# A change to a kernel

A Trainium2 kernel in Tile for eight cores. Each change is traced through the code before it is run; then its result is given, and at the end why.

## The inputs

From the reference program:

~~~python
D_MODEL = 1024
BATCH = 1
SEQ = 1024
DEPTH = 1
PLE_DIM = 256
EPS = 1e-6
GMLP_WIDTH = 1024
GMLP_GROUPS = 4
GMLP_GROUP_DIM = GMLP_WIDTH // GMLP_GROUPS
GMLP_CHUNK = 128
HGRN_HEADS = 8
HGRN_KEY_DIM = 128
HGRN_VAL_DIM = 128
HGRN_FORGET_WIDTH = HGRN_HEADS * HGRN_KEY_DIM
HGRN_WIDTH = HGRN_HEADS * HGRN_VAL_DIM
HGRN_CHUNK = 32
COL_SIZES = (GMLP_WIDTH, GMLP_WIDTH, GMLP_WIDTH, HGRN_FORGET_WIDTH, HGRN_FORGET_WIDTH, HGRN_WIDTH, HGRN_WIDTH, D_MODEL, D_MODEL)
IN_COLS = sum(COL_SIZES)
SPLIT_POINTS = tuple(int(c) for c in np.cumsum(COL_SIZES)[:-1])
kernel_name = "hybrid_gmlp_hgrn2_gated_block"
_first_inputs = setup_float32
_narrow_inputs = setup_float32
~~~

The reference program's inputs, by name, type and shape, before any split over the cores:

~~~text
x: bfloat16 [1, 1024, 1024]
p: bfloat16 [1, 1, 1024, 256]
w_in: bfloat16 [1, 1024, 9216]
gmlp_ln_g: bfloat16 [1, 1024]
gmlp_ln_b: bfloat16 [1, 1024]
gmlp_w_s: bfloat16 [1, 4, 128, 128]
gmlp_b_s: bfloat16 [1, 4, 128]
hgrn_lb_logits: bfloat16 [2, 1024]
hgrn_norm_g: bfloat16 [1, 8, 128]
w_branch_a: bfloat16 [1, 1024, 1024]
w_branch_b: bfloat16 [1, 1024, 1024]
w_out: bfloat16 [1, 1024, 1024]
g_pre: bfloat16 [1, 1024]
g_post: bfloat16 [1, 1024]
w_ple: bfloat16 [1, 256, 1024]
w_ple_gate: bfloat16 [1, 1024, 1024]
b_ple_gate: bfloat16 [1, 1024]
g_ple: bfloat16 [1, 1024]
~~~

## The kernel

This version passes the check below.

~~~python
from concourse import mybir, bass
import concourse.tile as tile
from concourse.libnrt import get_dma_mask_from_physical, logical_to_physical_core_id, PhysicalAddress
BF = mybir.dt.bfloat16
F16 = mybir.dt.float16
F32 = mybir.dt.float32
ACT = mybir.ActivationFunctionType
OP = mybir.AluOpType
AX = ("core_a", "core_b", "hbm")
EPS = 1e-6
FLOOR = 1e-4
POOL = mybir.EngineType.Pool
def input_shard_spec():
    return {
        "x": (None, AX, None),
        "gmlp_ln_g": (None, AX),
        "gmlp_ln_b": (None, AX),
        "gmlp_w_s": (None, ("core_a", "core_b"), None, None),
        "gmlp_b_s": (None, ("core_a", "core_b"), None),
        "hgrn_lb_logits": (None, AX),
        "hgrn_norm_g": (None, AX, None),
    }
def kernel(tc, ins, outs):
    nc = tc.nc
    out = outs[0]
    G = [list(range(8))]
    V, S, P, T, Y = nc.vector, nc.scalar, nc.gpsimd, nc.tensor, nc.sync
    x = ins["x"][0]
    win = ins["w_in"][0].rearrange("(k p) c -> p k c", p=128)
    with (
        tc.sbuf_pool(name="sb", bufs=1) as sb,
        tc.sbuf_pool(name="wk", bufs=2) as wk,
        tc.psum_pool(name="psA", bufs=1) as psA,
        tc.psum_pool(name="psB", bufs=4) as psB,
        tc.psum_pool(name="psC", bufs=3) as psC,
    ):
        def st(shape, dt=BF, name=None, tag=None):
            return sb.tile(shape, dt, name=name, tag=tag or name)
        def wt(shape, dt, name, tag):
            return wk.tile(shape, dt, name=name, tag=tag)
        def pa(shape, dt, name):
            return psA.tile(shape, dt, name=name, tag="a")
        def pb(shape, dt, name):
            return psB.tile(shape, dt, name=name, tag="b")
        def pc(shape, dt, name):
            return psC.tile(shape, dt, name=name, tag="c")
        hT = st([128, 8, 8, 128], BF, "hT")
        r_st = st([128, 8, 16], F32, "r_st")
        r_g = [st([128, 8, 2, 64], F16, f"r_g{w}") for w in range(2)]
        r_ya = [st([128, 8, 64], BF, f"r_ya{w}") for w in range(2)]
        r_ob = [st([128, 8, 64], BF, f"r_ob{w}") for w in range(2)]
        xo = st([128, 1024], BF, "xo")
        r_out = st([128, 8, 1024], BF, "r_out")
        coll = tc.collective(
            replica_groups=G,
            shared_outs=[hT[:], r_st[:], r_g[0][:], r_g[1][:], r_ya[0][:], r_ya[1][:], r_ob[0][:], r_ob[1][:], xo[:], r_out[:]],
            sems=11,
        )
        with coll as cc, tc.manual_schedule():
            xm = st([128, 1024], BF, "xm")
            Y.dma_start(out=xm[:, 0:512], in_=x[:, 0:512])
            S.dma_start(out=xm[:, 512:1024], in_=x[:, 512:1024])
            w = {}
            S.preload_act_table_set("exp_and_others")
            def load_w(name, col, width=128):
                w[name] = st([128, 8, width], BF, "w_" + name)
                Y.dma_start(out=w[name][:], in_=win[:, :, bass.ds(spid * width + col * 1024, width)])
            def cload(shape, src, name, dt=BF, eng=Y):
                t = st(shape, dt, name)
                eng.dma_start(out=t[:], in_=src)
                return t
            gpr = cload([8, 128], ins["g_pre"][0].rearrange("(k p) -> k p", p=128), "gpr", eng=S)
            lbl = cload([128, 2], ins["hgrn_lb_logits"].rearrange("a p -> p a"), "lbl", eng=S)
            zz = st([128, 512], BF, "zz")
            V.memset(zz[:].bitcast(F32), 0.0)
            def warm(widths):
                for n in widths:
                    wps = pc([128, 512], F32, "warm")
                    T.matmul(wps[:, 0:n], zz[:, 0:128], zz[:, 0:n], start=True, stop=True)
            warm([512] * 7)
            nh = st([128, 8], F32, "nh")
            P.memset(nh[:], -0.5)
            ident = st([128, 128], BF, "ident")
            P.memset(ident[:], 1.0)
            P.affine_select(out=ident[:], in_=ident[:], pattern=[[-1, 128]], compare_op=OP.is_equal,
                            fill=0.0, base=0, channel_multiplier=1)
            msk = st([128, 128], BF, "msk")
            P.memset(msk[:], 1.0)
            P.affine_select(out=msk[:], in_=msk[:], pattern=[[1, 128]], compare_op=OP.is_ge,
                            fill=0.0, base=0, channel_multiplier=-1)
            P.memset(msk[0:64, 64:128], 0.0)
            tril = st([128, 128], BF, "tril")
            P.memset(tril[:], 1.0)
            P.affine_select(out=tril[:], in_=tril[:], pattern=[[-1, 128]], compare_op=OP.is_ge,
                            fill=0.0, base=0, channel_multiplier=1)
            def rsq(ap):
                P.tensor_tensor(ap, ap, nh[0:ap.shape[0], 0:ap.shape[-1]], OP.pow)
            ones = st([128, 128], BF, "ones")
            V.memset(ones[:], 1.0)
            onesd = st([128, 128], BF, "onesd")
            V.memset(onesd[:], 1.0 / 128.0)
            ones32 = st([128, 128], F32, "ones32")
            V.memset(ones32[:], 1.0)
            spid = nc.sync.partition_id()
            load_w("f", 4)
            load_w("inp", 5)
            ws = cload([128, 128], ins["gmlp_w_s"][0, 0], "ws")
            po = st([128, 256], BF, "po")
            for wv in range(2):
                Y.dma_start(out=po[wv * 64:(wv + 1) * 64, :], in_=ins["p"][0, 0, bass.ds(spid * 64 + wv * 512, 64), :])
            mine = st([128, 8, 128], BF, "mine")
            ssx = st([128, 6], F32, "ssx")
            junk = wt([128, 512], BF, "junk", "qt")
            junk2 = wt([128, 512], BF, "junk2", "za")
            tpg = pa([128, 8], BF, "tpg")
            T.transpose(tpg[:], gpr[:], ident[0:8, 0:8])
            warm([512] * 1)
            for n in range(2):
                c0 = n * 512
                S.activation(junk[:, n * 256:(n + 1) * 256], xm[:, c0:c0 + 256], ACT.Square, scale=1.0 / 32.0,
                             accum_out=ssx[:, n:n + 1])
                V.scalar_tensor_tensor(junk2[:, n * 256:(n + 1) * 256], xm[:, c0 + 256:c0 + 512], 1.0 / 1024.0,
                                       xm[:, c0 + 256:c0 + 512], OP.mult, OP.mult, accum_out=ssx[:, 2 + n:3 + n])
            V.scalar_tensor_tensor(ssx[:, 4:5], ssx[:, 0:1], EPS, ssx[:, 2:3], OP.add, OP.add)
            rx = st([128, 1], F32, "rx")
            V.scalar_tensor_tensor(rx[:], ssx[:, 1:2], ssx[:, 3:4], ssx[:, 4:5], OP.add, OP.add)
            rsq(rx[:])
            gpre = st([128, 8], F32, "gpre")
            V.tensor_copy(gpre[:], tpg[:])
            dgx = st([128, 128], BF, "dgx")
            V.tensor_scalar(dgx[:], ident[:], rx[:], None, OP.mult)
            for n in range(4):
                if n == 0:
                    tps = [pool_([128, 128], F32, "tp0") for pool_ in (pc, pb)]
                else:
                    tp = pc([128, 2, 128], F32, "tp")
                for k in range(2):
                    T.matmul(tps[k][:] if n == 0 else tp[:, k, :], xm[:, (n * 2 + k) * 128:(n * 2 + k + 1) * 128], dgx[:], start=True, stop=True)
                if n == 0:
                    S.activation(mine[:, 1, :], tps[1][:], ACT.Copy, scale=gpre[:, 1:2])
                    V.tensor_scalar(mine[:, 0, :], tps[0][:], gpre[:, 0:1], None, OP.mult)
                else:
                    V.tensor_tensor(mine[:, n * 2:n * 2 + 2, :], tp[:],
                                    gpre[:, n * 2:n * 2 + 2].unsqueeze(2).to_broadcast((128, 2, 128)), OP.mult)
                inc = cc.remote_dma_broadcast_einops(
                    hT[:, :, n * 2:n * 2 + 2, :].rearrange("p r k t -> p r (k t)"),
                    mine[:, n * 2:n * 2 + 2, :].rearrange("p k t -> p (k t)"),
                    remote_sem=cc.sems[7 + n], repeat="R p f -> S p R f")
            kalls = [st([128, 9, 512], BF, f"kall{hf}") for hf in range(2)]
            for ka in kalls:
                P.memset(ka[:, 1:8, :].rearrange("p i c -> p (i c)").bitcast(F32), 0.0)
            pid = nc.partition_id()
            for arm in tc.SwitchCoreId([POOL], n=128):
                me = arm.logical % 8
                base = arm.logical - me
                ph = [logical_to_physical_core_id(base + r, node_id_4=0, trn_type="TRN2") for r in range(8)]
                half = slice((me // 4) * 64, (me // 4) * 64 + 64)
                for i in range(2):
                    to = (me % 4) * 2 + i
                    ad = PhysicalAddress.from_phys(ph[to])
                    cc.remote_dma(xo[half, :], xm[i * 64:(i + 1) * 64, :], remote_sem=cc.sems[5], pid=ad.pnc,
                                  routing_id=ad.rid, dma_engine_mask=get_dma_mask_from_physical(ph[me], ph[to]))
                n_x = sum(bin(get_dma_mask_from_physical(ph[r], ph[me])).count("1") for r in (me // 2, 4 + me // 2))
                cc.wait_inc(cc.sems[5], n_x, acquire=[xo[:]])
            for n in range(4):
                cc.wait_inc(cc.sems[7 + n], inc, acquire=[hT[:, :, n * 2:n * 2 + 2, :]])
            warm([512] * 3)
            wm = st([128, 128], BF, "wm")
            V.tensor_tensor(wm[:], ws[:], tril[:], OP.mult)
            tpw = pa([128, 128], BF, "tpw")
            T.transpose(tpw[:], wm[:], ident[:])
            wT = st([128, 128], BF, "wT")
            S.copy(wT[:], tpw[:])
            pT = st([128, 2, 128], BF, "pT")
            tpp = pb([128, 2, 128], BF, "tpp")
            for k in range(2):
                T.transpose(tpp[:, k, :], po[:, k * 128:(k + 1) * 128], ident[:])
            S.copy(pT[:], tpp[:])
            warm([512] * 3)
            w["v"] = st([128, 8, 128], BF, "w_v")
            V.tensor_copy(w["v"][:, 0, 0:1], mine[:, 7, 0:1])
            Y.dma_start(out=w["v"][:], in_=win[:, :, bass.ds(spid * 128 + 1024, 128)])
            hg = cload([128, 1], ins["hgrn_norm_g"].rearrange("a h p -> p (a h)"), "hg")
            lng = cload([128, 1], ins["gmlp_ln_g"].rearrange("a p -> p a"), "lng")
            lnb_b = cload([128, 128], ins["gmlp_ln_b"][0:1, :].to_broadcast((128, 128)), "lnb_b")
            bs_b = cload([128, 128], ins["gmlp_b_s"][0, 0:1, :].to_broadcast((128, 128)), "bs_b")
            load_w("u", 0)
            load_w("q", 3)
            load_w("zb", 6)
            load_w("za", 2)
            load_w("gate", 7, 256)
            gpostT = cload([128, 8], ins["g_post"][0].rearrange("(k p) -> p k", p=128), "gpostT")
            gpleT = cload([128, 8], ins["g_ple"][0].rearrange("(k p) -> p k", p=128), "gpleT")
            def wfull(name, kk_):
                src = ins[name][0]
                t = st([128, kk_, 1024], BF, name)
                for k in range(kk_):
                    Y.dma_start(out=t[:, k, :], in_=src[k * 128:(k + 1) * 128, :])
                return [t[:, k, :] for k in range(kk_)]
            wpl = wfull("w_ple", 2)
            wba = wfull("w_branch_a", 8)
            wbb = wfull("w_branch_b", 8)
            vbd = st([128, 8, 2, 128], BF, "vbd")
            V.memset(vbd[:].rearrange("p a b c -> p (a b c)").bitcast(F32), 0.0)
            d1 = st([128, 1024], F32, "d1")
            V.memset(d1[:], 0.0)
            ld = st([128, 8], F32, "ld")
            V.tensor_tensor(ld[:, 0:1], lbl[:, 0:1], lbl[:, 1:2], OP.subtract)
            S.activation(ld[:, 1:2], ld[:, 0:1], ACT.Tanh, scale=0.5)
            V.tensor_scalar(ld[:, 2:3], ld[:, 1:2], -0.25, 0.25, OP.mult, OP.add)
            V.tensor_scalar(ld[:, 3:4], ld[:, 1:2], 0.25, 0.75, OP.mult, OP.add)
            qs = 128.0 ** -0.5
            V.tensor_scalar(ld[:, 4:5], ld[:, 2:3], -qs, None, OP.mult)
            V.tensor_scalar(ld[:, 5:6], ld[:, 2:3], qs, None, OP.mult)
            Bc, Ac, nBs, Cs = ld[:, 2:3], ld[:, 3:4], ld[:, 4:5], ld[:, 5:6]
            def hs_(hf):
                return slice(hf * 512, (hf + 1) * 512)
            def hTw(k, hf):
                return hT[:, hf * 4:hf * 4 + 4, k, :]
            def proj_T(wt_, hf, mid=None, at=4):
                ps = pb([128, 512], F32, "pj")
                o3 = ps[:].rearrange("p (r t) -> p r t", r=4)
                for k in range(8):
                    if isinstance(mid, dict):
                        if k in mid:
                            mid[k]()
                    elif k == at and mid is not None:
                        mid()
                    T.matmul(o3, wt_[:, k, :], hTw(k, hf), start=(k == 0), stop=(k == 7))
                return ps
            def proj_tok(wt_, hf):
                ps = pb([128, 4, 128], F32, "pt")
                for i in range(4):
                    for k in range(8):
                        T.matmul(ps[:, i, :], hT[:, hf * 4 + i, k, :], wt_[:, k, :], start=(k == 0), stop=(k == 7))
                return ps
            kk = st([128, 1024], BF, "kk")
            Pc = st([128, 1024], F32, "Pc")
            iP = st([128, 1024], BF, "iP")
            CI = st([128, 128], F32, "CI")
            CE = st([128, 128], F32, "CE")
            cz = st([128, 128], F32, "cz")
            cd = st([128, 128], F32, "cd")
            V.memset(cd[:], 0.0)
            V.memset(CE[:].rearrange("p (c j) -> p c j", j=8)[:, :, 0:1], 1.0)
            vg = st([128, 8, 128], BF, "vg")
            s_st = st([128, 16], F32, "s_st")
            gu = st([128, 1024], BF, "gu")
            Sst = [st([128, 128], F32, "S0", tag="S0")]
            V.memset(Sst[0][:], 0.0)
            def f_kk(hf, th):
                S.activation(kk[:, hs_(hf)], th[:], ACT.Identity, scale=nBs, bias=Cs)
            def f_act(hf, ps):
                th = wt([128, 512], F32, "th", "th")
                S.activation(th[:], ps[:], ACT.Tanh, scale=0.5)
                return th
            def f_chain(hf, th):
                hs = hs_(hf)
                Fg = wt([128, 512], F32, "Fg", "Fg")
                if hf == 0:
                    V.tensor_scalar(Fg[:], th[:], Bc, Ac, OP.mult, OP.add)
                else:
                    S.activation(Fg[:], th[:], ACT.Identity, scale=Bc, bias=Ac)
                V.tensor_scalar(Fg[:], Fg[:], FLOOR, None, OP.max)
                f8 = Fg[:].rearrange("p (b r) -> p b r", r=8)
                d8 = d1[:, hs].rearrange("p (b r) -> p b r", r=8)
                V.tensor_copy(d8[:, :, 0:1], f8[:, :, 0:1])
                V.memset(f8[:, :, 0:1], 0.0)
                V.tensor_tensor_scan(Pc[:, hs], Fg[:], d1[:, hs], 0.0, OP.mult, OP.add)
            def c_ops():
                Bt = Pc[:].rearrange("p (b r) -> p b r", r=8)[:, :, 7]
                z8 = cz[:].rearrange("p (c j) -> p c j", j=8)
                c8 = cd[:].rearrange("p (c j) -> p c j", j=8)
                yield V.tensor_copy(cz[:], Bt)
                yield V.tensor_copy(c8[:, :, 0:1], z8[:, :, 0:1])
                yield V.memset(z8[:, :, 0:1], 0.0)
                yield V.tensor_tensor_scan(CI[:], cz[:], cd[:], 0.0, OP.mult, OP.add)
                yield V.tensor_copy(CE[:].rearrange("p (c j) -> p c j", j=8)[:, :, 1:8],
                                    CI[:].rearrange("p (c j) -> p c j", j=8)[:, :, 0:7])
            def inp_copy(hf, ps):
                S.copy(vbd[0:64, hf * 4:hf * 4 + 4, 0, :], ps[0:64, :, :])
                S.copy(vbd[64:128, hf * 4:hf * 4 + 4, 1, :], ps[64:128, :, :])
            def v_act(hf, ps):
                for i in range(4):
                    ii = hf * 4 + i
                    S.activation(vg[:, ii, :], ps[:, i, :], ACT.Gelu, accum_out=s_st[:, ii:ii + 1])
            def v_sq(hf):
                for i in range(4):
                    ii = hf * 4 + i
                    jk = wt([128, 128], BF, "jkv", "jkv")
                    V.scalar_tensor_tensor(jk[:], vg[:, ii, :], 1.0, vg[:, ii, :], OP.mult, OP.mult,
                                           accum_out=s_st[:, 8 + ii:9 + ii])
            q8 = st([128, 1024], BF, "q8")
            qp = st([128, 1024], BF, "qp")
            sc_sb = st([128, 1024], BF, "sc_sb")
            kT = st([128, 8, 128], BF, "kT")
            zb = st([128, 1024], BF, "zb")
            Sb = []
            def k_chain(hf, levels):
                hs = hs_(hf)
                ka = kalls[hf]
                B4 = Pc[:, hs].rearrange("p (c j r) -> p c j r", j=8, r=8)[:, :, :, 7]
                kb4 = ka[:, 0, :].rearrange("p (c j r) -> p c j r", j=8, r=8)
                for i in levels:
                    if i == 0:
                        V.tensor_tensor(ka[:, 0, :], iP[:, hs], kk[:, hs], OP.mult)
                        for j in range(1, 8):
                            cur = ka[:, j, :].rearrange("p (c j r) -> p c j r", j=8, r=8)
                            P.tensor_copy(cur[:, :, j, :], kb4[:, :, j, :])
                        continue
                    prev = ka[:, i - 1, :].rearrange("p (c j r) -> p c j r", j=8, r=8)
                    cur = ka[:, i, :].rearrange("p (c j r) -> p c j r", j=8, r=8)
                    V.tensor_tensor(cur[:, :, 0:i, :].rearrange("p c j r -> p c (j r)"),
                                    prev[:, :, 0:i, :].rearrange("p c j r -> p c (j r)"),
                                    B4[:, :, i - 1:i].to_broadcast((128, 8, 8 * i)), OP.mult)
            def h_kT(hf):
                tp = pa([128, 4, 128], BF, "tpk")
                for g in range(4):
                    T.transpose(tp[:, g, :], kalls[hf][:, 8, g * 128:(g + 1) * 128], ident[:])
                if hf == 0:
                    V.tensor_copy(kT[:, 0:4, :], tp[:])
                else:
                    S.copy(kT[:, 4:8, :], tp[:])
            def h_up(hf):
                ups = []
                for gp in range(2):
                    up = pc([128, 2, 256], F32, "up")
                    for g in range(2):
                        gg = hf * 4 + gp * 2 + g
                        T.matmul(up[:, g, :], kT[:, gg, :], vbd[:, gg, :, :], start=True, stop=True)
                    ups.append(up)
                return ups
            def h_state(hf, ups, c):
                ci = hf * 8 + c
                Sb.append(st([128, 128], BF, f"Sb{ci}", tag=f"Sb{ci % 8}"))
                S.copy(Sb[ci][:], Sst[ci][:])
                Sst.append(st([128, 128], F32, f"S{ci + 1}", tag=f"S{(ci + 1) % 4}"))
                V.scalar_tensor_tensor(Sst[ci + 1][:], Sst[ci][:], CI[:, ci * 8 + 7:ci * 8 + 8],
                                       ups[c // 4][:, (c // 2) % 2, (c % 2) * 128:(c % 2 + 1) * 128], OP.mult, OP.add)
            def h_q_act(hf, ps):
                qt = wt([128, 512], BF, "qt", "qt")
                S.activation(qt[:], ps[:], ACT.Silu)
                return qt
            def h_q(hf, qt):
                hs = hs_(hf)
                V.tensor_tensor(q8[:, hs], qt[:], Pc[:, hs], OP.mult)
                V.tensor_tensor(qp[:, hs].rearrange("p (b r) -> p b r", r=8),
                                q8[:, hs].rearrange("p (b r) -> p b r", r=8),
                                CE[:, hf * 64:(hf + 1) * 64].unsqueeze(2).to_broadcast((128, 64, 8)), OP.mult)
            def h_score(hf):
                sc = pc([128, 512], F32, "sc")
                for g in range(4):
                    t0 = g * 128
                    q4 = q8[:, hf * 512 + t0:hf * 512 + t0 + 128].rearrange("p (c j r) -> p c j r", j=8, r=8)
                    o4 = sc[:, t0:t0 + 128].rearrange("p (c j r) -> p c j r", j=8, r=8)
                    for i in range(8):
                        T.matmul(o4[:, :, i, :], kalls[hf][:, i, t0:t0 + 128], q4[:, :, i, :], start=True, stop=True)
                return sc
            def h_mask(hf, sc):
                V.tensor_tensor(sc_sb[:, hs_(hf)].rearrange("p (g t) -> p g t", t=128),
                                sc[:].rearrange("p (g t) -> p g t", t=128),
                                msk[:].unsqueeze(1).to_broadcast((128, 4, 128)), OP.mult)
            def h_out(hf):
                op = pc([128, 512], F32, "op")
                for g in range(4):
                    gg = hf * 4 + g
                    for c in range(2):
                        ci = gg * 2 + c
                        lc = g * 128 + c * 64
                        tt = slice(hf * 512 + lc, hf * 512 + lc + 64)
                        T.matmul(op[:, lc:lc + 64], vbd[:, gg, c, :], sc_sb[:, tt], start=True, stop=False)
                        T.matmul(op[:, lc:lc + 64], Sb[ci][:], qp[:, tt], start=False, stop=True)
                osq = wt([128, 512], BF, "osq", "sq")
                S.activation(osq[:], op[:], ACT.Square)
                return op, osq
            def h_ss(hf, osq):
                ss = pa([128, 4], F32, "ss")
                for g in range(4):
                    T.matmul(ss[:, g:g + 1], osq[:, g * 128:(g + 1) * 128], ones[:, 0:1], start=True, stop=True)
                return ss
            def h_rs4(ss):
                rs4 = wt([128, 4], F32, "rs4", "rs4")
                V.tensor_scalar(rs4[:], ss[:], 1.0 / 128, EPS, OP.mult, OP.add)
                rsq(rs4[:])
                return rs4
            def h_t1(hf, op):
                t1 = wt([128, 512], F32, "t1", "th")
                V.scalar_tensor_tensor(t1[:], op[:], hg[:], zb[:, hs_(hf)], OP.mult, OP.mult)
                return t1
            def h_dg(rs4):
                dg = wt([128, 512], BF, "dg", "dg")
                for g in range(4):
                    V.tensor_scalar(dg[:, g * 128:(g + 1) * 128], ident[:], rs4[:, g:g + 1], None, OP.mult)
                return dg
            def h_rs(dg):
                rs = pa([128, 512], F32, "rs")
                T.matmul(rs[:], ones[:], dg[:], start=True, stop=True)
                return rs
            def h_ob(hf, t1, rs):
                V.tensor_tensor(zb[:, hs_(hf)], t1[:], rs[:], OP.mult)
            def h_send(hf):
                return cc.remote_dma_broadcast_einops(r_ob[hf][:], zb[:, hs_(hf)].rearrange("p (s f) -> p s f", s=8),
                                                      remote_sem=cc.sems[1 + hf], rearrange="R p S f -> S p R f")
            tg_st = [st([128, 8, 2, 64], F16, f"tgs{wv}") for wv in range(2)]
            def gate_half(hf, i, mid=None, at=4):
                pg = proj_T(w["gate"][:, :, i * 128:(i + 1) * 128], hf, mid, at)
                S.activation(tg_st[hf][:, :, i, :], pg[:].rearrange("p (s f) -> p s f", f=64), ACT.Tanh, scale=0.5)
            def gate_send(hf):
                return cc.remote_dma_broadcast_einops(
                    r_g[hf][:].rearrange("p r i f -> p r (i f)"), tg_st[hf][:].rearrange("p s i f -> p s (i f)"),
                    remote_sem=cc.sems[(1, 3)[hf]], rearrange="R p S f -> S p R f")
            def gmlp_b(wT):
                bwp = pa([128, 128], F32, "bwp")
                T.matmul(bwp[:], lnb_b[:], wT[:], start=True, stop=False)
                T.matmul(bwp[:], onesd[:], bs_b[:], start=False, stop=True)
                bw = st([128, 128], F32, "bw")
                S.copy(bw[:], bwp[:])
                return bw
            mu = st([128, 8], F32, "mu")
            va = st([128, 8], F32, "va")
            nmr = st([128, 8], F32, "nmr")
            def gmlp_stats():
                lst = st([128, 16], F32, "lst")
                V.tensor_reduce(lst[:], r_st[:].rearrange("p r f -> p f r"), mybir.AxisListType.X, OP.add)
                V.tensor_scalar(mu[:], lst[:, 0:8], 1.0 / 1024, None, OP.mult)
                msq = st([128, 8], F32, "msq")
                V.tensor_tensor(msq[:], mu[:], mu[:], OP.mult)
                V.scalar_tensor_tensor(va[:], lst[:, 8:16], 1.0 / 1024, msq[:], OP.mult, OP.subtract)
                V.tensor_scalar(va[:], va[:], 0.0, EPS, OP.max, OP.add)
                rsq(va[:])
            def gmlp_vn(hf):
                for i in range(hf * 4, hf * 4 + 4):
                    if hf == 0:
                        V.tensor_scalar(vg[:, i, :], vg[:, i, :], mu[:, i:i + 1], va[:, i:i + 1], OP.subtract, OP.mult)
                        continue
                    S.activation(vg[:, i, :], vg[:, i, :], ACT.Identity, scale=va[:, i:i + 1], bias=nmr[:, i:i + 1])
            def za_act(hf, pz):
                za = wt([128, 512], BF, "za", "za")
                S.activation(za[:], pz[:], ACT.Silu)
                return za
            def za_mul(hf, za):
                V.tensor_tensor(gu[:, hs_(hf)], gu[:, hs_(hf)], za[:], OP.mult)
            def gmlp_mm(hf, wT):
                gp = pc([128, 4, 128], F32, "gp")
                for n in range(4):
                    T.matmul(gp[:, n, :], vg[:, hf * 4 + n, :], wT[:], start=True, stop=True)
                return gp
            def gmlp_out(hf, gp, bw):
                hs = hs_(hf)
                gt = wt([128, 4, 128], BF, "gt", "sq")
                V.scalar_tensor_tensor(gt[:], gp[:], lng[:], bw[:].unsqueeze(1).to_broadcast((128, 4, 128)), OP.mult, OP.add)
                V.tensor_tensor(gu[:, hs], gt[:].rearrange("p n t -> p (n t)"), gu[:, hs], OP.mult)
            def gmlp_send(hf):
                hs = hs_(hf)
                return cc.remote_dma_broadcast_einops(r_ya[hf][:], gu[:, hs].rearrange("p (s f) -> p s f", s=8),
                                                      remote_sem=cc.sems[1 + hf], rearrange="R p S f -> S p R f")
            xoT = st([128, 8, 128], BF, "xoT")
            def own_T():
                tpx = pa([128, 8, 128], BF, "tpx")
                for k in range(8):
                    T.transpose(tpx[:, k, :], xo[:, k * 128:(k + 1) * 128], ident[:])
                S.copy(xoT[:], tpx[:])
            fps = [pb([128, 512], F32, f"fps{hf}") for hf in range(2)]
            ip0 = pb([128, 4, 128], F32, "pt")
            pair = [[(i, k) for i in range(4) for k in (2 * p_, 2 * p_ + 1)] for p_ in range(4)]
            IPO = (pair[0], pair[1], pair[2][:4], pair[2][4:] + pair[3])
            for kp in range(4):
                for hf in range(2):
                    for k in (2 * kp, 2 * kp + 1):
                        T.matmul(fps[hf][:].rearrange("p (r t) -> p r t", r=4), w["f"][:, k, :], hTw(k, hf),
                                 start=(k == 0), stop=(k == 7))
                for i, k in IPO[kp]:
                        T.matmul(ip0[:, i, :], hT[:, i, k, :], w["inp"][:, k, :], start=(k == 0 and i == 0), stop=(k == 7 and i == 3))
            th0 = f_act(0, fps[0])
            th1 = f_act(1, fps[1])
            f_chain(0, th0)
            f_chain(1, th1)
            f_kk(0, th0)
            S.preload_act_table_set("natural_log_exp_and_others")
            def inv_P(hf):
                S.activation(d1[:, hs_(hf)], Pc[:, hs_(hf)], ACT.Ln)
                S.activation(iP[:, hs_(hf)], d1[:, hs_(hf)], ACT.Exp, scale=-1.0)
            inv_P(0)
            ip1 = proj_tok(w["inp"], 1)
            inp_copy(0, ip0)
            inv_P(1)
            inp_copy(1, ip1)
            f_kk(1, th1)
            S.preload_act_table_set("gelu_and_others")
            fill = c_ops()
            for lv in range(9):
                k_chain(0, range(lv, lv + 1))
                next(fill, None)
            v0 = proj_tok(w["v"], 0)
            v1 = proj_tok(w["v"], 1)
            u0 = proj_T(w["u"], 0)
            box = {}
            def mid_up0():
                box["up0"] = h_up(0)
            u1 = proj_T(w["u"], 1, {5: lambda: h_kT(0)})
            v_act(0, v0)
            v_act(1, v1)
            S.activation(gu[:, 0:512], u0[:], ACT.Gelu)
            S.activation(gu[:, 512:1024], u1[:], ACT.Gelu)
            S.preload_act_table_set("silu_and_others")
            k_chain(1, range(0, 4))
            pq0 = proj_T(w["q"], 0, {2: mid_up0})
            ups0 = box["up0"]
            for c in range(2):
                h_state(0, ups0, c)
                k_chain(1, range(4 + c, 5 + c))
            qt0 = h_q_act(0, pq0)
            for c in range(2, 4):
                h_state(0, ups0, c)
                k_chain(1, range(4 + c, 5 + c))
            h_q(0, qt0)
            def mid_b():
                box["bw"] = gmlp_b(wT)
            pq1 = proj_T(w["q"], 1, {6: mid_b})
            bw = box["bw"]
            for c in range(4, 8):
                h_state(0, ups0, c)
            sc0 = h_score(0)
            k_chain(1, range(8, 9))
            qt1 = h_q_act(1, pq1)
            h_mask(0, sc0)
            pz0 = proj_T(w["zb"], 0)
            S.activation(zb[:, 0:512], pz0[:], ACT.Silu)
            h_q(1, qt1)
            own_T()
            op0, osq0 = h_out(0)
            v_sq(0)
            v_sq(1)
            inc_st = cc.remote_dma_broadcast_einops(r_st[:], s_st[:], remote_sem=cc.sems[0], repeat="R p f -> S p R f")
            def mid_ss0():
                box["ss0"] = h_ss(0, osq0)
            pz1 = proj_T(w["zb"], 1, {3: lambda: h_kT(1), 7: mid_ss0})
            t10 = h_t1(0, op0)
            rs40 = h_rs4(box["ss0"])
            S.activation(zb[:, 512:1024], pz1[:], ACT.Silu)
            ups1 = h_up(1)
            sc1 = h_score(1)
            for c in range(0, 3):
                h_state(1, ups1, c)
            dg0 = h_dg(rs40)
            def mid_rs0():
                box["rs0"] = h_rs(dg0)
            pza0 = proj_T(w["za"], 0, mid_rs0)
            h_state(1, ups1, 3)
            h_mask(1, sc1)
            h_state(1, ups1, 4)
            h_ob(0, t10, box["rs0"])
            inc_ob = h_send(0)
            for c in range(5, 8):
                h_state(1, ups1, c)
            cc.wait_inc(cc.sems[0], inc_st, acquire=[r_st[:]])
            gmlp_stats()
            za0 = za_act(0, pza0)
            pza1 = proj_T(w["za"], 1)
            op1, osq1 = h_out(1)
            za1 = za_act(1, pza1)
            t11 = h_t1(1, op1)
            za_mul(0, za0)
            def mid_ss1():
                box["ss1"] = h_ss(1, osq1)
            def mid_rs1():
                box["rs1"] = h_rs(dg1)
            gate_half(0, 0, mid_ss1)
            rs41 = h_rs4(box["ss1"])
            V.scalar_tensor_tensor(nmr[:], mu[:], -1.0, va[:], OP.mult, OP.mult)
            gmlp_vn(0)
            dg1 = h_dg(rs41)
            gmlp_vn(1)
            gate_half(0, 1)
            gp0 = gmlp_mm(0, wT)
            inc_g = gate_send(0)
            gmlp_out(0, gp0, bw)
            inc_ya = gmlp_send(0)
            gate_half(1, 0, mid_rs1, 2)
            gp1 = gmlp_mm(1, wT)
            h_ob(1, t11, box["rs1"])
            inc_ob = h_send(1)
            za_mul(1, za1)
            gmlp_out(1, gp1, bw)
            inc_ya = gmlp_send(1)
            gate_half(1, 1)
            inc_g = gate_send(1)
            cc.wait_inc(cc.sems[1], inc_ob + inc_ya + inc_g, acquire=[r_ob[0][:], r_ya[0][:], r_g[0][:]])
            cc.wait_inc(cc.sems[2], inc_ob + inc_ya, acquire=[r_ob[1][:], r_ya[1][:]])
            cc.wait_inc(cc.sems[3], inc_g, acquire=[r_g[1][:]])
            wo = []
            for k, n in enumerate(("f", "inp", "v", "u", "q", "zb", "za", "gate")):
                wo.append(st([128, 1024], BF, f"wo{k}", tag="w_" + n))
                Y.dma_start(out=wo[k][:], in_=ins["w_out"][0, k * 128:(k + 1) * 128, :])
            bpg = st([128, 1024], BF, "bpg", tag="kk")
            Y.dma_start(out=bpg[:], in_=ins["b_ple_gate"][0:1, :].to_broadcast((128, 1024)))
            wg_t = st([128, 8, 8, 128], BF, "wg", tag="hT")
            wg = [wg_t[:, k, :, :].rearrange("p a b -> p (a b)") for k in range(8)]
            for k in range(8):
                Y.dma_start(out=wg[k], in_=ins["w_ple_gate"][0, k * 128:(k + 1) * 128, :])
            def mm1(ps, wt_, rhs, js, ks, bias=None, stop=True, first=True):
                for i, j in enumerate(js):
                    o = ps[:, j % ps.shape[1], :]
                    if bias is not None:
                        T.matmul(o, bias[:, j * 128:(j + 1) * 128], onesd[:, 0:64], start=(i == 0 and first), stop=False)
                    for k in ks:
                        T.matmul(o, wt_[k][:, j * 128:(j + 1) * 128], rhs[:, k, :], start=False,
                                 stop=(stop and k == 7 and j == js[-1]))
            def mm64(ps, wt_, rhs, js, bias=None):
                for j in js:
                    o = ps[:, j % ps.shape[1], :]
                    if bias is not None:
                        T.matmul(o, bias[:, j * 128:(j + 1) * 128], onesd[:, 0:64], start=True, stop=False)
                    for k in range(8):
                        T.matmul(o, wt_[k][:, j * 128:(j + 1) * 128], rhs[:, k, :],
                                 start=(k == 0 and bias is None), stop=(k == 7))
            J = range(8)
            sqh = st([128, 5, 64], BF, "sqh")
            P.memset(sqh[:, 4, :], 0.0)
            sqb = st([128, 9, 64], BF, "sqb")
            P.memset(sqb[:, 8, :], 0.0)
            def p64(name):
                return pb([128, 8, 64], F32, name)
            def h64(name):
                return [pb([128, 4, 64], F32, f"{name}{h}") for h in range(2)]
            def g16(wv):
                return r_g[wv][:].rearrange("p r i f -> p (r i) f")
            HJ = (slice(0, 4), slice(4, 8))
            def jr(h):
                return range(h * 4, h * 4 + 4)
            def stage_a1(wv):
                pya = p64("pya")
                mm64(pya, wba, r_ya[wv], J)
                ma = wt([128, 8, 64], BF, "ma", "qt")
                V.scalar_tensor_tensor(ma[:], g16(wv)[:, 0:8, :], 1.0, pya[:], OP.add, OP.mult)
                return ma
            def a2_tiles():
                return (h64("pyb"), wt([128, 8, 64], BF, "mb", "za"), wt([128, 8, 64], BF, "mg", "dg"))
            def a2_post(wv, ma, tiles, h, mid=None):
                pyb, mb, mg = tiles
                js = HJ[h]
                V.scalar_tensor_tensor(mb[:, js, :], g16(wv)[:, 8 + h * 4:12 + h * 4, :], 1.0, pyb[h][:], OP.add, OP.mult)
                if mid is not None:
                    mid()
                V.tensor_tensor(mg[:, js, :], ma[:, js, :], mb[:, js, :], OP.add)
            def b_tiles(wv):
                return (sqb if wv else wt([128, 8, 64], BF, "sq", "sq")), wt([128, 8, 64], F32, "og", "Fg")
            def b_sq(t, pout, h):
                js = HJ[h]
                S.activation(t[0][:, js, :], pout[h][:], ACT.Square, scale=0.5 / 32.0)
            def b_og(t, pout, h):
                V.tensor_tensor(t[1][:, HJ[h], :], pout[h][:], gpostT[:, HJ[h]].unsqueeze(2).to_broadcast((128, 4, 64)), OP.mult)
            def ssum(sq, n, js=range(8), ss=None):
                if ss is None:
                    ss = pa([128, 1], F32, "ss" + n)
                for j in js:
                    T.matmul(ss[:], sq[:, j:j + 2, :].rearrange("p j t -> p (j t)"), ones[:, 0:1],
                             start=(j == js[0]), stop=(j == js[-1]))
                return ss
            def b_r(wv, ss):
                rr = wt([128, 1], F32, "rr", "rr")
                V.tensor_scalar(rr[:], ss[:], 4.0, 4.0 * EPS, OP.mult, OP.add)
                rsq(rr[:])
                return rr
            def b_d(rr):
                d64 = wt([128, 64], F32, "d64", "d64")
                V.tensor_scalar(d64[:], ident[:, 0:64], rr[:], None, OP.mult)
                return d64
            def b_R(d64):
                R = pa([128, 64], F32, "R")
                T.matmul(R[:], ones32[:], d64[:], start=True, stop=True)
                return R
            def pv(t, js):
                h = js.start // 4
                return t[:, js.start - 4 * h:js.stop - 4 * h, h, :]
            def b_x1(wv, og, R, ogb, x1T, parts):
                for js in parts:
                    b_og_r(wv, og, R, ogb, js)
                    b_add(wv, ogb, x1T, js)
            def b_og_r(wv, og, R, ogb, js):
                V.tensor_tensor(ogb[:, js, :], og[:, js, :],
                                R[:].unsqueeze(1).to_broadcast((128, js.stop - js.start, 64)), OP.mult)
            def b_add(wv, ogb, x1T, js):
                V.tensor_tensor(pv(x1T, js), ogb[:, js, :], xoT[:, js, wv * 64:(wv + 1) * 64], OP.add)
            def x1_tiles():
                return wt([128, 8, 64], BF, "ogb", "sq"), wt([128, 4, 2, 64], BF, "x1T", "x1T")
            sq2s = [st([128, 9, 64], BF, f"sq2{wv}") for wv in range(2)]
            def c_tiles(wv):
                return (wt([128, 8, 64], BF, "tg", "tg"), wt([128, 4, 2, 64], BF, "eg", "eg"), sq2s[wv],
                        wt([128, 4, 2, 64], BF, "egg", "egg"))
            class KV:
                def __init__(self, t):
                    self.t = t
                def __getitem__(self, ix):
                    k = ix[1]
                    return self.t[:, k % 4, k // 4, :]
            QJ = (slice(0, 4), slice(4, 6), slice(6, 8))
            def c_tanh(t, pg, h, J_=HJ):
                S.activation(t[0][:, J_[h], :], pg[h][:], ACT.Sigmoid)
            def c_eg(wv, t, js):
                V.tensor_tensor(pv(t[1], js), t[0][:, js, :], eh[:, js, wv * 64:(wv + 1) * 64], OP.mult)
            def c_egg(wv, t, js, eng=P):
                eng.tensor_tensor(pv(t[3], js), pv(t[1], js), gpb[:, js, :], OP.mult)
            def c_sq(t, js, dup=True):
                S.activation(t[2][:, js, :], pv(t[1], js), ACT.Square, scale=1.0 / 32.0)
                if js.start == 0 and dup:
                    S.activation(t[2][:, 8, :], t[1][:, 0, 0, :], ACT.Square, scale=1.0 / 32.0)
            def c_sq_v(t, js):
                V.scalar_tensor_tensor(t[2][:, js, :], pv(t[1], js), 1.0 / 1024.0, pv(t[1], js), OP.mult, OP.mult)
            def tr(t, pool, n):
                ps = pool([128, 4, 128], F32, n)
                for j in range(4):
                    T.matmul(ps[:, j, :], t[:, j, :, :].rearrange("p h t -> p (h t)"), ident[:], start=True, stop=True)
                return ps[:].rearrange("p j c -> p (j c)")
            eps_c = st([128, 1], F32, "eps_c")
            P.memset(eps_c[:], EPS)
            def c_rs(ss):
                r2 = wt([128, 1], F32, "r2", "r2")
                S.activation(r2[:], ss[:], ACT.Sqrt, bias=eps_c[:])
                V.reciprocal(r2[:], r2[:])
                return r2
            def c_r(ss):
                r2 = wt([128, 1], F32, "r2", "r2")
                V.tensor_scalar(r2[:], ss[:], EPS, None, OP.add)
                rsq(r2[:])
                return r2
            OS = ((7, 8, 9, 10), (0, 5, 4, 6))
            fos = [st([128, 512], BF, f"fo{wv}") for wv in range(2)]
            def c_fo(wv, pe, r2, x1k, n):
                cs = slice(n * 256, (n + 1) * 256)
                V.scalar_tensor_tensor(fos[wv][:, cs], pe[:, cs], r2[:], x1k[:, cs], OP.mult, OP.add)
            def gather():
                for arm in tc.SwitchCoreId([POOL], n=128):
                    me = arm.logical % 8
                    base = arm.logical - me
                    ph = [logical_to_physical_core_id(base + r, node_id_4=0, trn_type="TRN2") for r in range(8)]
                    pa0 = PhysicalAddress.from_phys(ph[0])
                    mask = get_dma_mask_from_physical(ph[me], ph[0])
                    n = sum(bin(get_dma_mask_from_physical(ph[r], ph[0])).count("1") for r in range(1, 8))
                    for wv, h in [(wv, h) for wv in range(2) for h in OH]:
                        cs = slice(h * 256, (h + 1) * 256)
                        sem = cc.sems[OS[wv][h]]
                        if me:
                            cc.remote_dma(r_out[wv * 64:(wv + 1) * 64, me, cs], fos[wv][(h // 2) * 64:(h // 2) * 64 + 64, (h % 2) * 256:(h % 2) * 256 + 256], remote_sem=sem,
                                          pid=pa0.pnc, routing_id=pa0.rid, dma_engine_mask=mask)
                        else:
                            cc.wait_inc(sem, n, acquire=[r_out[wv * 64:(wv + 1) * 64, 1:8, cs]])
            OH = (0, 2, 1, 3)
            def self_store(eng, wv):
                eng.dma_start(out=out[0, wv * 512:wv * 512 + 64, :].rearrange("p (h c) -> h p c", h=2), in_=fos[wv][:])
            def store(wv):
                dst = out[0, wv * 512:(wv + 1) * 512, :].rearrange("(r p) d -> p r d", p=64)
                for h in OH:
                    cs = slice(h * 256, (h + 1) * 256)
                    (P if h < 2 else Y).dma_start(out=dst[:, 1:, cs], in_=r_out[wv * 64:(wv + 1) * 64, 1:, cs])
            eh = st([128, 8, 128], BF, "eh")
            def e_proj(ns):
                for n in ns:
                    ep = pc([128, 4, 128], F32, "ep")
                    for j in range(4):
                        c0 = (n * 4 + j) * 128
                        for k in range(2):
                            T.matmul(ep[:, j, :], wpl[k][:, c0:c0 + 128], pT[:, k, :], start=(k == 0), stop=(k == 1))
                    ns = slice(n * 4, n * 4 + 4)
                    S.copy(eh[:, ns, :], ep[:])
            S.preload_act_table_set("sigmoid_and_others")
            gpb = st([128, 8, 64], BF, "gpb")
            P.tensor_copy(gpb[:], gpleT[:].unsqueeze(2).to_broadcast((128, 8, 64)))
            ma0 = stage_a1(0)
            tx = (p64("pyb0"), wt([128, 8, 64], BF, "mb", "za"), wt([128, 8, 64], BF, "mg", "dg"))
            mm64(tx[0], wbb, r_ob[0], J)
            V.scalar_tensor_tensor(tx[1][:], g16(0)[:, 8:16, :], 1.0, tx[0][:], OP.add, OP.mult)
            V.tensor_tensor(tx[2][:], ma0[:], tx[1][:], OP.add)
            mg0 = tx[2]
            ma1 = stage_a1(1)
            po0 = h64("po0")
            tb0 = b_tiles(0)
            for h in range(2):
                mm64(po0[h], wo, mg0, jr(h))
                b_sq(tb0, po0, h)
                b_og(tb0, po0, h)
            ta = a2_tiles()
            P.tensor_tensor(sqh[:, 0:4, :], tb0[0][:, 0:4, :], tb0[0][:, 4:8, :], OP.add)
            mm64(ta[0][0], wbb, r_ob[1], jr(0))
            a2_post(1, ma1, ta, 0)
            mm64(ta[0][1], wbb, r_ob[1], range(4, 6))
            ss0 = ssum(sqh, "0", range(4))
            rr0 = b_r(0, ss0)
            mm64(ta[0][1], wbb, r_ob[1], range(6, 8))
            box["d"] = None
            a2_post(1, ma1, ta, 1, lambda: box.update(d=b_d(rr0)))
            d640 = box["d"]
            mg1 = ta[2]
            e_proj((0,))
            e_proj((1,))
            po1 = h64("po1")
            tb1 = b_tiles(1)
            R0 = b_R(d640)
            ogb0, x1t0 = x1_tiles()
            b_x1(0, tb0[1], R0, ogb0, x1t0, HJ)
            x1T0 = KV(x1t0)
            mm64(po1[0], wo, mg1, range(0, 4))
            b_sq(tb1, po1, 0)
            b_og(tb1, po1, 0)
            mm64(po1[1], wo, mg1, jr(1))
            b_sq(tb1, po1, 1)
            b_og(tb1, po1, 1)
            pg0 = [pb([128, 4, 64], F32, "pg00"), pb([128, 2, 64], F32, "pg01"), pb([128, 2, 64], F32, "pg02")]
            tc0 = c_tiles(0)
            mm64(pg0[0], wg, x1T0, range(0, 2), bias=bpg)
            ss1 = ssum(tb1[0], "1")
            mm64(pg0[0], wg, x1T0, range(2, 4), bias=bpg)
            c_tanh(tc0, pg0, 0, QJ)
            d641 = b_d(b_r(1, ss1))
            mm64(pg0[1], wg, x1T0, range(4, 6), bias=bpg)
            c_tanh(tc0, pg0, 1, QJ)
            c_eg(0, tc0, QJ[0])
            c_egg(0, tc0, QJ[0])
            mm1(pg0[2], wg, x1T0, (6,), range(0, 5), bpg, False)
            R1 = b_R(d641)
            ogb1, x1t1 = x1_tiles()
            x1T1 = KV(x1t1)
            b_og_r(1, tb1[1], R1, ogb1, HJ[0])
            c_eg(0, tc0, QJ[1])
            c_egg(0, tc0, QJ[1])
            c_sq(tc0, QJ[0])
            mm1(pg0[2], wg, x1T0, (6,), range(5, 8), None, False)
            mm1(pg0[2], wg, x1T0, (7,), range(8), bpg, True, False)
            c_tanh(tc0, pg0, 2, QJ)
            px0 = tr(x1t0, pc, "px")
            b_add(1, ogb1, x1t1, HJ[0])
            c_eg(0, tc0, QJ[2])
            c_egg(0, tc0, QJ[2])
            b_og_r(1, tb1[1], R1, ogb1, HJ[1])
            b_add(1, ogb1, x1t1, HJ[1])
            for js in QJ[1:]:
                c_sq(tc0, js)
            x1k0 = wt([128, 512], BF, "x1k", "x1k")
            S.copy(x1k0[:], px0)
            pg1 = [pb([128, 4, 64], F32, "pg10"), pb([128, 2, 64], F32, "pg11"), pb([128, 2, 64], F32, "pg12")]
            tc1 = c_tiles(1)
            mm1(pg1[0], wg, x1T1, range(4), (), bpg, False)
            mm1(pg1[1], wg, x1T1, (4, 5), (), bpg, False)
            mm1(pg1[2], wg, x1T1, (6, 7), (), bpg, False)
            mm1(pg1[0], wg, x1T1, range(4), range(0, 4), None, False)
            s20 = ssum(tc0[2], "20")
            r20 = c_r(s20)
            mm1(pg1[0], wg, x1T1, (0, 1), range(4, 8), None, False)
            pe0 = tr(tc0[3], pc, "pe")
            mm1(pg1[0], wg, x1T1, (2, 3), range(4, 8))
            c_tanh(tc1, pg1, 0, QJ)
            c_fo(0, pe0, r20, x1k0, 0)
            c_eg(1, tc1, QJ[0])
            mm1(pg1[1], wg, x1T1, (4, 5), range(8))
            c_tanh(tc1, pg1, 1, QJ)
            c_sq(tc1, QJ[0], False)
            c_fo(0, pe0, r20, x1k0, 1)
            V.scalar_tensor_tensor(tc1[2][:, 8, :], tc1[1][:, 0, 0, :], 1.0 / 1024.0, tc1[1][:, 0, 0, :], OP.mult, OP.mult)
            mm1(pg1[2], wg, x1T1, (6, 7), range(8))
            c_eg(1, tc1, QJ[1])
            c_egg(1, tc1, QJ[0], V)
            c_tanh(tc1, pg1, 2, QJ)
            S.preload_act_table_set("sqrt_and_others")
            c_eg(1, tc1, QJ[2])
            c_sq_v(tc1, QJ[1])
            c_sq_v(tc1, QJ[2])
            px1 = tr(x1t1, pc, "px")
            s21 = ssum(tc1[2], "21")
            c_egg(1, tc1, HJ[1], V)
            pe1 = tr(tc1[3], pc, "pe")
            x1k1 = wt([128, 512], BF, "x1k", "x1k")
            V.tensor_copy(x1k1[:, 0:256], px1[:, 0:256])
            r21 = c_rs(s21)
            S.copy(x1k1[:, 256:512], px1[:, 256:512])
            c_fo(1, pe1, r21, x1k1, 0)
            c_fo(1, pe1, r21, x1k1, 1)
            gather()
            with tc.If(pid == 0):
                self_store(Y, 0)
                store(0)
                self_store(Y, 1)
                store(1)
~~~

## The check

Each version is built for the chip and then run in the instruction-level simulator with its race detector on. The run must end, and the outputs must be finite and agree with the reference within bounds. A version can fail by a data race, a semaphore race, a deadlock, NaN or inf, wrong values, a read of memory that it has not written, or a refusal by the build. The simulator fills memory that was never written with NaN and refuses most reads of bytes that still belong to an earlier tile. Tile gives a tile its slot at its first write; tiles of one tag take their slots in the order in which the code first writes them, while other ready work may be reordered; a deadlock over slots is found when the kernel is built.

## Change 1, to the kernel above

~~~diff
--- before.py
+++ after.py
@@ -49,11 +49,11 @@
         r_g = [st([128, 8, 2, 64], F16, f"r_g{w}") for w in range(2)]
         r_ya = [st([128, 8, 64], BF, f"r_ya{w}") for w in range(2)]
         r_ob = [st([128, 8, 64], BF, f"r_ob{w}") for w in range(2)]
-        xo = st([128, 1024], BF, "xo")
+        xoT = st([128, 2, 8, 64], BF, "xoT")
         r_out = st([128, 8, 1024], BF, "r_out")
         coll = tc.collective(
             replica_groups=G,
-            shared_outs=[hT[:], r_st[:], r_g[0][:], r_g[1][:], r_ya[0][:], r_ya[1][:], r_ob[0][:], r_ob[1][:], xo[:], r_out[:]],
+            shared_outs=[hT[:], r_st[:], r_g[0][:], r_g[1][:], r_ya[0][:], r_ya[1][:], r_ob[0][:], r_ob[1][:], xoT[:], r_out[:]],
             sems=11,
         )
         with coll as cc, tc.manual_schedule():
@@ -146,6 +146,11 @@
                     hT[:, :, n * 2:n * 2 + 2, :].rearrange("p r k t -> p r (k t)"),
                     mine[:, n * 2:n * 2 + 2, :].rearrange("p k t -> p (k t)"),
                     remote_sem=cc.sems[7 + n], repeat="R p f -> S p R f")
+            tpx = pa([128, 8, 128], BF, "tpx")
+            for k in range(8):
+                T.transpose(tpx[:, k, :], xm[:, k * 128:(k + 1) * 128], ident[:])
+            xmT = st([128, 2, 8, 64], BF, "xmT")
+            S.copy(xmT[:].rearrange("p i k t -> p k i t"), tpx[:].rearrange("p k (i t) -> p k i t", i=2))
             kalls = [st([128, 9, 512], BF, f"kall{hf}") for hf in range(2)]
             for ka in kalls:
                 P.memset(ka[:, 1:8, :].rearrange("p i c -> p (i c)").bitcast(F32), 0.0)
@@ -154,14 +159,14 @@
                 me = arm.logical % 8
                 base = arm.logical - me
                 ph = [logical_to_physical_core_id(base + r, node_id_4=0, trn_type="TRN2") for r in range(8)]
-                half = slice((me // 4) * 64, (me // 4) * 64 + 64)
+                half = me // 4
                 for i in range(2):
                     to = (me % 4) * 2 + i
                     ad = PhysicalAddress.from_phys(ph[to])
-                    cc.remote_dma(xo[half, :], xm[i * 64:(i + 1) * 64, :], remote_sem=cc.sems[5], pid=ad.pnc,
+                    cc.remote_dma(xoT[:, half, :, :], xmT[:, i, :, :], remote_sem=cc.sems[5], pid=ad.pnc,
                                   routing_id=ad.rid, dma_engine_mask=get_dma_mask_from_physical(ph[me], ph[to]))
                 n_x = sum(bin(get_dma_mask_from_physical(ph[r], ph[me])).count("1") for r in (me // 2, 4 + me // 2))
-                cc.wait_inc(cc.sems[5], n_x, acquire=[xo[:]])
+                cc.wait_inc(cc.sems[5], n_x, acquire=[xoT[:]])
             for n in range(4):
                 cc.wait_inc(cc.sems[7 + n], inc, acquire=[hT[:, :, n * 2:n * 2 + 2, :]])
             warm([512] * 3)
@@ -454,12 +459,6 @@
                 hs = hs_(hf)
                 return cc.remote_dma_broadcast_einops(r_ya[hf][:], gu[:, hs].rearrange("p (s f) -> p s f", s=8),
                                                       remote_sem=cc.sems[1 + hf], rearrange="R p S f -> S p R f")
-            xoT = st([128, 8, 128], BF, "xoT")
-            def own_T():
-                tpx = pa([128, 8, 128], BF, "tpx")
-                for k in range(8):
-                    T.transpose(tpx[:, k, :], xo[:, k * 128:(k + 1) * 128], ident[:])
-                S.copy(xoT[:], tpx[:])
             fps = [pb([128, 512], F32, f"fps{hf}") for hf in range(2)]
             ip0 = pb([128, 4, 128], F32, "pt")
             pair = [[(i, k) for i in range(4) for k in (2 * p_, 2 * p_ + 1)] for p_ in range(4)]
@@ -527,15 +526,15 @@
             pz0 = proj_T(w["zb"], 0)
             S.activation(zb[:, 0:512], pz0[:], ACT.Silu)
             h_q(1, qt1)
-            own_T()
-            op0, osq0 = h_out(0)
             v_sq(0)
             v_sq(1)
+            def mid_o0():
+                box["o0"] = h_out(0)
             inc_st = cc.remote_dma_broadcast_einops(r_st[:], s_st[:], remote_sem=cc.sems[0], repeat="R p f -> S p R f")
             def mid_ss0():
-                box["ss0"] = h_ss(0, osq0)
-            pz1 = proj_T(w["zb"], 1, {3: lambda: h_kT(1), 7: mid_ss0})
-            t10 = h_t1(0, op0)
+                box["ss0"] = h_ss(0, box["o0"][1])
+            pz1 = proj_T(w["zb"], 1, {2: mid_o0, 4: lambda: h_kT(1), 7: mid_ss0})
+            t10 = h_t1(0, box["o0"][0])
             rs40 = h_rs4(box["ss0"])
             S.activation(zb[:, 512:1024], pz1[:], ACT.Silu)
             ups1 = h_up(1)
@@ -681,7 +680,7 @@
                 V.tensor_tensor(ogb[:, js, :], og[:, js, :],
                                 R[:].unsqueeze(1).to_broadcast((128, js.stop - js.start, 64)), OP.mult)
             def b_add(wv, ogb, x1T, js):
-                V.tensor_tensor(pv(x1T, js), ogb[:, js, :], xoT[:, js, wv * 64:(wv + 1) * 64], OP.add)
+                V.tensor_tensor(pv(x1T, js), ogb[:, js, :], xoT[:, wv, js, :], OP.add)
             def x1_tiles():
                 return wt([128, 8, 64], BF, "ogb", "sq"), wt([128, 4, 2, 64], BF, "x1T", "x1T")
             sq2s = [st([128, 9, 64], BF, f"sq2{wv}") for wv in range(2)]
~~~

### Trace

1. Hunks in order.
 - Hunk 1: `xo` [128,1024] bf16 leaves `shared_outs`; `xoT` [128,2,8,64] bf16 takes its place.
 - Hunk 2: eight transposes of `xm` into `tpx` (psA, tag "a", one slot), and an `S.copy` into the new `xmT` [128,2,8,64].
 - Hunk 3: `half` becomes an index; the remote copy moves `xmT[:, i]` to `xoT[:, half]` on `cc.sems[5]`; the wait acquires `xoT`.
 - Hunk 4: `own_T` and the old local `xoT` go.
 - Hunk 5: `own_T()` is dropped; `h_out(0)` moves after `v_sq` and into `pz1` at k=2; `h_kT(1)` moves from k=3 to k=4; results go through `box["o0"]`.
 - Hunk 6: `b_add` reads `xoT[:, wv, js, :]`.

2. Space. `xo` and the old `xoT` were 2048 bytes per partition each. The new `xoT` is 2*8*64*2 = 2048 and `xmT` is 2048. The net change is 0. PSUM pools keep 1+4+3 = 8 banks, and `tpx` is 8*128*2 = 2048 bytes, exactly one bank.

3. Who writes what hunk 2 reads? `xm` columns 0:512 and 512:1024 come from the two opening DMAs, and all 1024 columns are covered by k = 0..7. `ident` is made by `P.memset` and `P.affine_select` earlier and was already used for `tpg`. Both sources are written before the first read.

4. Are the transposes legal in one bank? Each output is 128 bf16 columns with unit step, 256 bytes starting at k*256, so every pair fills an aligned word. The Trainium skill says that a 2-byte transpose into PSUM places each element at its own address when runs are even and 4-byte aligned, and that it overwrites rather than accumulates. The clearing of bits by each transpose leaves data intact, so columns from k=0 survive k=7. The bank is fully written before `S.copy`.

5. Is the copy legal? Output view `"p i k t -> p k i t"` has steps k=64, i=512, t=1 and counts 8, 2, 64. Input view `"p k (i t) -> p k i t"` has steps 128, 64, 1 with the same counts. Partition plus three free dims fits the operand's step/count pairs. ScalarE may read PSUM in bf16 and write SBUF. Result: `xmT[p,i,k,t] = tpx[p,k,i*64+t] = xm[i*64+t, k*128+p]`. All 1024 elements of a partition are written: (k,i)=(0,0) lands at 0, (4,1) at 768, (7,1) at 960..1023.

6. Can the single psA slot block? Order of first writes is now `tpg`, `tpx`, `tpw`, ... `tpg` is released by `V.tensor_copy(gpre[:], tpg[:])`, issued before the `tp` matmuls. `tpx` is released by its `S.copy`, and `tpw` comes later on TensorE. The S queue ahead of that copy holds the Square ops and `mine[:, 1, :]`, which need only local work already issued. No remote wait stands before the copy. The slot cycle closes.

7. Does the exchange send the right bytes? Case me=0: half 0; i=0 goes to core 0, i=1 to core 1. Case me=5: half 1; (5%4)*2 = 2, so `xmT[:,0]` goes to core 2 and `xmT[:,1]` to core 3. Case me=7: half 1, to 6 and 7. Core 3 therefore receives senders 1 and 5, each with i=1, in slots 0 and 1. Before, sender 5 wrote its rows 64..127 to `xo[64:128]`, which `own_T` turned into columns 64..127 of `xoT[:,k,:]`. The new `xoT[:,1,k,t]` holds that same value. Both halves of the tile are written, by different cores to disjoint bytes.

8. Does the increment count still hold? `n_x` sums mask bits over senders `me // 2` and `4 + me // 2`; for core 3 that is 1 and 5, as found. Each copy passes the same `get_dma_mask_from_physical(ph[me], ph[to])`. The shape goes from 64 partitions of 2048 bytes to 128 partitions of 1024 contiguous bytes; both have a partition count divisible by 16. The code ties the count to the mask only, as the gather does with its 64-row, 512-byte copies. How the builder splits the copy is not printed, but no count in the code depends on the shape. Dim 0 steps one row on both sides, which respects the Trainium skill's warning on SBUF-side access patterns.

9. Could a send read `xmT` too early, or a peer write `xoT` into bytes in use? The send is a Tile access of `xmT` following `S.copy` in code order, so the dependency is drawn. `xmT` has its own tag and is never rewritten. `xoT` has its own tag in a bufs=1 pool, sits among the shared outputs, and no local instruction writes it. Its only readers are the `b_add` calls, after `wait_inc(cc.sems[5], n_x, acquire=[xoT[:]])` in every arm. The acquire covers both slots.

10. Does Pool deadlock across cores? Each arm issues two sends, then waits. The data sent needs only local work from steps 3 to 6. So every core sends before any core must receive.

11. `cc.sems[5]` is used again in `OS[1][1]`. A peer's gather reaches that line only after waits on data that core 0 sends after its own wait on the arm's exchange. The order of the two uses is unaltered by the hunks.

12. Hunk 5, names. `mid_o0` stores `(op, osq)` in `box["o0"]`. The dict runs k=2, then 4, then 7, so `mid_ss0` finds `box["o0"][1]` set. `h_t1(0, box["o0"][0])` runs after `proj_T` returns. No remaining line uses `op0` or `osq0`; `own_T` has no other call.

13. Does `h_out(0)` find its operands inside `pz1`? It reads `vbd`, `sc_sb[:,0:512]` from `h_mask(0)`, `Sb[0..7]` from eight `h_state(0, ...)` calls, and `qp` from `h_q(0)`. All are issued before `pz1`. `Sb8`, which reuses tag `Sb0`, is first written in `h_state(1, ups1, 0)`, after `pz1`.

14. psC slots: the order remains up, up, sc0, op0, up, up, sc1, op1. `op0` takes the slot of the first `up`, whose last reader is `h_state(0, ups0, 3)`, already issued. TensorE pausing at k=2 with `pz1` open waits only on V and S work that does not read `pz1`. `S.activation(zb[:, 512:1024], pz1[:])` comes after the Square in program order.

15. Do interleaved accumulation groups harm each other? `pz1` is in psB, `op` in psC, `tpk` and `ss0` in psA. The Trainium skill states that a starting matmul clears bits only in its own bank, so the k=0..1 sums in `pz1` survive.

16. psA in that region: `bwp`, then `tpk`, then `ss0`. `bwp` is released by `S.copy(bw...)`. `tpk` needs `kalls[1][:,8]`, written by `k_chain(1, range(8, 9))`, issued earlier. `ss0` at k=7 waits for `S.copy(kT[:, 4:8, :], tp[:])` and for `osq`. S order is Square, then the kT copy; TensorE order is `op`, k=2..3, transposes, k=4..6, `ss0`. Each S instruction waits on TensorE work ahead of the TensorE wait, so no cycle forms.

17. V neighbours: `v_sq` now precedes `h_out`, reads `vg` from `v_act`, and fills `s_st[:,8:16]` before the `r_st` broadcast. `h_out` itself issues nothing on V, so nothing is starved. The "sq" tag still sees `osq` of half 0 first, then half 1.

18. Hunk 6 shapes: `xoT[:, wv, js, :]` with js of 4 is [128,4,64], equal to `ogb[:, js, :]` and `pv(x1T, js)`. Values match by step 7 for wv 0 and 1. All operands are bf16 in SBUF starting at partition 0.

19. Weighing: no certain or possible fault remains. The riskiest new access is the remote write into `xoT[:, half, :, :]`, closed by the acquiring wait on `cc.sems[5]` with an unchanged mask count. The reordering around `pz1` closes on separate banks and on earlier-issued producers. The forecast is that the version passes.

Verdict before the run: it passes the check (chance of passing: 88 in 100).

### Result

The version failed with a semaphore race.

~~~text
concourse.bass_interp.WorkerRaceCondition: Worker process crashed during simulation: 1 (exit code 1)
Worker 1 raised bass_rust.SemaphoreRace: core 6 (I-2145) increments semaphore 106:collective_5_88 from 24 to 32 and is ordered neither after DVE's earlier waits for it nor after every update those waits counted: on hardware it may be what one of them saw instead.
~~~

## Trying a fix

Core 6 raises `collective_5` from 24 to 32, apart from DVE's earlier waits. Slot 5 has two uses: the exchange (`n_x`, senders 0 and 4 on core 0), then `OS[1][1]` in `gather()`, where only core 0 receives. Likely 24 from the exchange, then 32. Here `cc.wait_inc` executes nothing; step 11 took it for a wait. `own_T` used to make TensorE wait before core 0's later broadcasts. Dropping it leaves `b_add` as first reader of `xoT`, after core 0's last broadcast, so a peer's gather follows neither that DVE wait nor the arrival of both exchange copies. Repair must let core 0 see the exchange before sending what peers need. A small DVE read before `h_ob(0, ...)` does so without another semaphore; `r_ob[0]` reaches every peer.

~~~diff
--- before.py
+++ after.py
@@ -549,4 +549,5 @@
             h_mask(1, sc1)
             h_state(1, ups1, 4)
+            V.tensor_copy(zz[:, 0:2], xoT[:, :, 0, 0])
             h_ob(0, t10, box["rs0"])
             inc_ob = h_send(0)
~~~

The copy reads both halves of `xoT`, so DVE waits for `n_x` before `h_ob(0, ...)` and `h_send(0)`. Every peer's output depends on that broadcast, so its gather increment follows the counted updates, even if `b_add` waits again. The data of the exchange sends needs only early local work, so no cycle forms. `zz` has no reader after `warm`, and no space is added. The remaining risk is a fault hidden behind this one, such as slot order around `pz1`. Chance of passing: 86 in 100.

The patched version passed the check.

The run confirms that the race is gone and that no other fault shows in the simulator; the patched version was not run on a chip. The patch cures the fault. It gives up some freedom: on every core DVE now waits for the exchange before `h_ob(0, ...)`. "Repair must let core 0 see the exchange" is too strong: by the code, a slot of its own for that gather part would also end the reuse.

## Why change 1 failed

The rule is the detector's, as the message states it: an increment has to be ordered after the earlier waits on its semaphore, or after every update they counted. Before the change TensorE took the wait in `own_T()`, and its later matmuls fed `h_send(0)`, whose data peers need before their gather.

On a chip only the checker objects (not run): harm would need an exchange copy issued near the start to be still in flight when the gather begins.

The trace in hindsight. Step 11 visited the right place and closed it wrongly: "A peer's gather reaches that line only after waits on data that core 0 sends after its own wait on the arm's exchange." The diff itself moves the access that takes the wait. Listing core 0's sends that follow the first `b_add` in the code gives none that reaches a peer, so the chain ends there; in the patched version `h_send(0)` follows the first read of `xoT`.

"The order of the two uses is unaltered by the hunks" holds only for the lines of the code; as a claim that the gather's increments still follow the wait it is false too. Step 10 errs likewise in saying each arm "then waits"; Pool is not held, though its conclusion of no deadlock stands. Step 9 did not ask which later sends follow the read of `xoT`. Step 19 repeated the error.

To carry over. When a change moves or removes the first reader of an `acquire=` buffer whose semaphore is used again, find the engine that now carries the wait and check that every later increment is still ordered after that wait, for example through a send that depends on it, or else after every increment that the wait counted.
